# A change to a kernel

A Trainium2 kernel in raw Bass. Each change is traced through the code before it is run; then its result is given, and at the end why.

## The inputs

From the reference program:

~~~python
D_MODEL = 1024
BATCH = 1
SEQ = 1024
DEPTH = 1
CHUNK = 64
MIX_WIDTH = D_MODEL
CONV_WIDTH = MIX_WIDTH // 2
CONV_KERNEL = 31
HGRN_WIDTH = MIX_WIDTH - CONV_WIDTH
HGRN_HEAD_DIM = 128
HGRN_HEADS = HGRN_WIDTH // HGRN_HEAD_DIM
IN_WIDTH = 2 * CONV_WIDTH + 4 * HGRN_WIDTH
D_FF = -(-8 * D_MODEL // (3 * 256)) * 256
N_MOD = 6
EPS = 1e-6
kernel_name = "hymba_conformer_hgrn2_adaln_block"
_drawn_inputs = setup_inputs
def setup_inputs(seed: int = 0) -> dict:
    key = jax.random.key(seed)
    ks = jax.random.split(key, 20)
    nrm = lambda k, shape, s: jax.random.normal(k, shape, jnp.float32) * s
    gain = lambda k, shape: 1.0 + nrm(k, shape, 0.05)
    return {
        "x": nrm(ks[0], (BATCH, SEQ, D_MODEL), 1.0),
        "c": nrm(ks[1], (BATCH, D_MODEL), 1.0),
        "w_ada": nrm(ks[2], (DEPTH, D_MODEL, N_MOD * D_MODEL), D_MODEL ** -0.5),
        "b_ada": nrm(ks[3], (DEPTH, N_MOD * D_MODEL), 0.02),
        "g_pre_mix": gain(ks[4], (DEPTH, D_MODEL)),
        "g_post_mix": gain(ks[5], (DEPTH, D_MODEL)),
        "w_in": nrm(ks[6], (DEPTH, D_MODEL, IN_WIDTH), D_MODEL ** -0.5),
        "conv_w": nrm(ks[7], (DEPTH, CONV_KERNEL, CONV_WIDTH), CONV_KERNEL ** -0.5),
        "conv_b": nrm(ks[8], (DEPTH, CONV_WIDTH), 0.02),
        "conv_ln_g": gain(ks[9], (DEPTH, CONV_WIDTH)),
        "conv_ln_b": nrm(ks[10], (DEPTH, CONV_WIDTH), 0.02),
        "hgrn_lower_bounds": nrm(ks[11], (DEPTH, HGRN_WIDTH), 0.1),
        "hgrn_norm_g": gain(ks[12], (DEPTH, HGRN_HEAD_DIM)),
        "w_out": nrm(ks[13], (DEPTH, MIX_WIDTH, D_MODEL), MIX_WIDTH ** -0.5),
        "g_pre_ffn": gain(ks[14], (DEPTH, D_MODEL)),
        "g_post_ffn": gain(ks[15], (DEPTH, D_MODEL)),
        "w_ffn_in": nrm(ks[16], (DEPTH, D_MODEL, 2 * D_FF), D_MODEL ** -0.5),
        "w_ffn_out": nrm(ks[17], (DEPTH, D_FF, D_MODEL), D_FF ** -0.5),
    }
def setup_inputs(seed=0):
    import zlib
    import numpy as np
    out = dict(_drawn_inputs(seed))
    spreads = {}
    factors = {'conv_b': 6.503, 'conv_ln_g': 2.985, 'conv_ln_b': 8.0, 'hgrn_norm_g': 3.073}
    for name, (base, spread) in spreads.items():
        noise = np.random.default_rng([zlib.crc32(name.encode()), seed]).standard_normal(out[name].shape)
        drawn = base * np.exp(spread * noise) if base else spread * noise
        out[name] = __import__('jax').numpy.asarray(drawn.astype(out[name].dtype))
    for name, factor in factors.items():
        out[name] = (out[name] * factor).astype(out[name].dtype)
    return out
~~~

## The kernel

This version passes the check below. Parts that the changes do not touch are left out, as marked.

~~~python
from contextlib import ExitStack
import concourse.bass as bass
from concourse import mybir
F32 = mybir.dt.float32
F32R = mybir.dt.float32r
BF16 = mybir.dt.bfloat16
I32 = mybir.dt.int32
ALU = mybir.AluOpType
ACT = mybir.ActivationFunctionType
AX_X = mybir.AxisListType.X
ds = bass.ds
P = 128
D = 1024
S = 1024
KT = D // P
TT = S // P
HALF = 512
# ... lines 18 to 42 left out
TAPS_FIRST = [37, 37, 37, 44]
# ... lines 44 to 48 left out
ITEMS = ["a0", "s2", "a1", "s1", "s3", "s4", "b1"]
STEPS = len(ITEMS)
LOADED = ["a0", "b0", "b1", "a1"]
E0 = 2
PAIRS = FB - 1
N_STEPS = 2 * STEPS * PAIRS
A11, S3, A22, A12, S1, S4, S2 = range(7)
OPERAND = [A11, A12, S3, S4, S1, A22, S2]
# ... lines 57 to 61 left out
def weight_places():
    at = {"a0": 0, "b0": 1, "b1": 2, "a1": 3, "s1": 4, "s2": 5, "s4": 6}
    spare = 7
    made = {}
    for e in range(E0, FFT + 1):
        at["s3"] = at["b0"]
        made[e] = at
        at = {"a0": spare, "b0": at["a0"], "b1": at["s2"], "a1": at["a1"], "s1": at["s1"], "s2": at["s3"],
              "s4": at["s4"]}
# ... lines 71 to 74 left out
END_HIGH = [8, 9, WEIGHT_PLACES[FFT - 1]["s1"], 10]
def step_at(e, s):
    return STEPS * (e - E0) + s
# ... lines 78 to 81 left out
class Tally:
    def __init__(self, eng, sem):
        self.eng, self.sem, self.n = eng, sem, 0
    def done(self, instruction):
        instruction.then_inc(self.sem, 1)
        self.n += 1
    def wait(self, behind=0):
        self.eng.wait_ge(self.sem, self.n - behind)
# ... lines 90 to 101 left out
def build(nc, t_in, out):
# ... lines 103 to 110 left out
    with ctx:
# ... lines 112 to 163 left out
        yt, u1, u2a, u2b, s3_raw, t_hi, t_lo, op_hi, op_lo = group([
            ("yt", [P, TT, D], F32), ("u1", [P, HALF], F32), ("u2a", [P, HALF], F32), ("u2b", [P, HALF], F32),
            ("s3_raw", [P, HALF], F32), ("t_hi", [P, 3, 4, HALF], F32R), ("t_lo", [P, 3, 4, HALF], F32R),
            ("op_hi", [P, 7, HALF], F32R), ("op_lo", [P, 7, HALF], F32R)])
        _, t_lo_f, _, gate = group([("before_t_lo_f", [P, TT + 2 + 6, D], F32), ("t_lo_f", [P, 3, 4, HALF], F32),
                                    ("before_gate", [P, 12, HALF], F32), ("gate", [P, D], F32)])
        u2 = (u2a, u2b)
# ... lines 171 to 238 left out
        t_full = sem("t_full")
        t_high = sem("t_high")
        t_ready = sem("t_ready")
# ... lines 242 to 280 left out
        def t_of(half):
            if half == 1:
                return f[:, :]
            first = S - 2 * S // half
            return tt[:, first:first + S // half]
# ... lines 286 to 288 left out
        def quarter(src, k, n):
            return src[k][:, :, n * HALF:(n + 1) * HALF]
        h_hi, h_lo = (ha_hi, hb_hi), (ha_lo, hb_lo)
        def quarter_sum(n):
            return yt[:, 2 * n:2 * n + 2, :].rearrange("p t (a n) -> p (t a) n", a=2)
# ... lines 294 to 316 left out
        def of_sum(e, n):
            return gu_sum, STEPS * (e - E0) + n
        def of_act(e, n):
            return gu_act, 3 * (e - E0) + n
        def of_loaded(k, e):
            return gu_loaded[k][e % 2], 16 * ((e - E0) // 2 + 1)
        def operand_at(bk, n):
            return op_ready, 7 * bk + n + 1
        def u1_ready(e):
            return of_sum(e, 7) if e >= E0 else (conv_u, 2 * e + 2)
        def u2_ready(e):
            return of_sum(e, 5) if e >= E0 else (conv_u, 2 * e + 1)
# ... lines 329 to 334 left out
        def modulated_to(g):
            kt = g % KT
            return full1[:, g % 2, :] if g < KT else quarter_sum(kt // 4)[:, kt % 4, :]
# ... lines 338 to 346 left out
        def _(sp):
# ... lines 348 to 416 left out
            load_half(E0, "a0")
            load_half(E0, "b0")
            apart(sp, (w_split, F0 + 4))
            load_half(E0, "b1")
            load_half(E0, "a1")
# ... lines 422 to 427 left out
            for e in range(E0, FFT):
                for s in range(STEPS):
                    bk, n = divmod(step_at(e, s), 2 * STEPS)
                    if s < 4:
                        if (e, s) == (E0, 0):
# ... lines 433 to 475 left out
        def _(pool):
            me = Tally(pool, pool_self)
            me.done(pool.memset(ident[:, :], 0.0))
            pool.memset(ones[:, :], 1.0).then_inc(consts_ready, 1)
            me.done(pool.memset(masks[:, :, :], 1.0))
            me.wait()
            pool.affine_select(out=ident[:, :], in_=ident[:, :], compare_op=ALU.not_equal, fill=1.0, base=0,
                               pattern=[[-1, P]], channel_multiplier=1).then_inc(consts_ready, 1)
            for n, half in enumerate(HALVES):
                blocks = P // (2 * half)
                m = masks[:, n, :].rearrange("s (b c) -> s b c", c=half)
                me.done(pool.affine_select(out=m, in_=m, compare_op=ALU.is_ge, fill=0.0, base=0,
                                           pattern=[[-2 * half, blocks], [0, half]], channel_multiplier=1))
                me.wait()
                me.done(pool.affine_select(out=m, in_=m, compare_op=ALU.is_ge, fill=0.0, base=half - 1,
                                           pattern=[[2 * half, blocks], [0, half]], channel_multiplier=-1))
            me.wait()
            pool.sem_inc(consts_ready, 1)
            def split(j, loads, free, to=None, after_ring=False):
# ... lines 495 to 498 left out
                me.done(pool.tensor_copy(hi, src))
                me.wait()
# ... lines 501 to 507 left out
            def add_ada(n):
# ... lines 509 to 511 left out
                pool.tensor_tensor(acc[:, :], acc[:, :], ada[:, n % 2, :], ALU.add).then_inc(ada_added, 1)
# ... lines 513 to 533 left out
            def split_plain(g):
# ... lines 535 to 540 left out
                me.done(pool.tensor_copy(w_hi[:, g % WS, :], src))
                me.wait()
# ... lines 543 to 545 left out
            def gu_sums(e, which):
                if which == "s1":
                    pool.wait_ge(*of_loaded("b0", e))
                    apart(pool, of_loaded("b1", e))
                    a, op, b = "b0", ALU.add, "b1"
                elif which == "s2":
                    pool.wait_ge(*of_loaded("a0", e))
                    pool.wait_ge(gu_weight_sum, 4 * (e - E0) + 1)
                    a, op, b = "s1", ALU.subtract, "a0"
                elif which == "s3":
                    a, op, b = "a0", ALU.subtract, "b0"
                else:
                    pool.wait_ge(*of_loaded("a1", e))
                    pool.wait_ge(gu_weight_sum, 4 * (e - E0) + 2)
                    a, op, b = "a1", ALU.subtract, "s2"
                if e == E0:
                    pool.wait_ge(w_used, F0 + 2)
                elif which != "s3":
                    pool.wait_ge(gu_done, step_at(e - 1, {"s1": 3, "s2": 4, "s4": 5}[which]) + 1)
                pool.tensor_tensor(weight_full(e, which), weight_full(e, a), weight_full(e, b), op
                                   ).then_inc(gu_weight_sum, 1)
            def gu_low_part(m):
                if m >= N_STEPS:
                    return
                e, s = E0 + m // STEPS, m % STEPS
# ... lines 571 to 581 left out
            def down_sums(bk, n):
# ... lines 583 to 587 left out
                elif n == 2:
# ... lines 589 to 592 left out
                    i_ = pool.tensor_tensor(total, place_full(10), extra, ALU.add)
# ... lines 594 to 602 left out
                i_.then_inc(down_weight_sum, 1)
            def end_low_part(n):
                pool.wait_ge(end_high, n + 1)
                pool.tensor_tensor(place_part(END_PLACES[n]), place_full(END_PLACES[n]), place_part(END_HIGH[n]),
                                   ALU.subtract).then_inc(end_low, 1)
            def weight_step(e, s):
                m = step_at(e, s)
                bk, n = divmod(m, 2 * STEPS)
                if e + 1 < FFT:
                    if s == 5:
                        gu_sums(e + 1, "s2")
                        gu_sums(e + 1, "s3")
                    if s == 6:
                        gu_sums(e + 1, "s4")
                elif s in (2, 4, 5):
                    for k in {2: (0,), 4: (1, 2), 5: (3,)}[s]:
                        end_low_part(k)
                gu_low_part(m + 2)
                if e + 1 < FFT and s == 4:
                    gu_sums(e + 1, "s1")
                if n in (0, 2, 4, 6):
                    down_sums(bk, n)
                if n % 2 == 0:
                    down_low_part(7 * bk + n // 2 + 1)
            def split_apart(n):
                g = N_IN + n
                split(g, 16 * (g // RAW + 1), None, (wo_hi[:, n - WS, :], wo_lo[:, n - WS, :]))
            pool.wait_ge(pe_slots, HEADS * len(SLOTS))
            pool.wait_ge(act_slots, HEADS * A_HEAD)
            for n in range(WS, N_OUT):
# ... lines 633 to 642 stand in the diff
                    weight_step(e, s)
            for t in range(TILES):
                pool.wait_ge(down_read, N_STEPS * 2 - TILES + t + 1)
                for i, cols in ((TILES + t, slice(0, HALF)), (t, slice(HALF, D))):
                    pool.tensor_tensor(yt[:, i, cols], yt[:, TILES + t, HALF:D], yt[:, i, cols], ALU.subtract
                                       ).then_inc(combined, 1)
            for n, i in enumerate(LAST[:-2]):
                pool.wait_ge(tail_read, TT + n + 1)
                pool.wait_ge(x1_back[i // 2], 16)
                pool.tensor_tensor(x1[:, i, :], x1[:, i, :], last_tmp[:, n % 2, :], ALU.add).then_inc(tail_done, 1)
        @block.scalar
        def _(act):
            me = Tally(act, act_self)
            def root_mean_square(src, junk, col, which, count):
                me.done(act.activation(junk, src, ACT.Square, accum_out=ss[:, which, col:col + 1]))
                me.wait()
                return act.activation(rs[:, which, col:col + 1], ss[:, which, col:col + 1], ACT.Sqrt,
                                      scale=1.0 / count, bias=EPS)
            a = lambda t, n: t.rearrange("l (r c) -> (l r) c", c=P)
            act.dma_start(rows_a[ROW_C:ROW_C + KT, :], a(t_in["c"], KT)).then_inc(c_loaded, 16)
            act.dma_start(rows_a[ROW_BADA:ROW_BADA + 48, :], a(t_in["b_ada"], 48)).then_inc(first_loaded, 16)
            act.dma_start(rows_a[ROW_GPRE1:ROW_GPRE1 + KT, :], a(t_in["g_pre_mix"], KT)).then_inc(first_loaded, 16)
            for row, name, n in ((ROW_GPOST1, "g_post_mix", 8), (ROW_GPRE2, "g_pre_ffn", 8), (ROW_GPOST2, "g_post_ffn", 8),
                                 (ROW_CB, "conv_b", 4), (ROW_LNG, "conv_ln_g", 4),
                                 (ROW_LNB, "conv_ln_b", 4), (ROW_LB, "hgrn_lower_bounds", 4),
                                 (ROW_NG, "hgrn_norm_g", 1)):
                act.dma_start(rows_a[row:row + n, :], a(t_in[name], n)).then_inc(vec_loaded, 16)
            act.dma_start(rows_b[:, :], t_in["conv_w"].rearrange("l j (t c) -> (l j t) c", c=P)).then_inc(vec_loaded, 16)
            act.wait_ge(c_turned, 1)
            act.activation(cond[:, :], bank(7)[:, 0:KT], ACT.Silu).then_inc(cond_ready, 1)
# ... lines 673 to 710 left out
            def evacuate(g):
# ... lines 712 to 724 left out
                elif kind == "f":
# ... lines 726 to 728 left out
                    me.done(act.activation(f[:, :], src, ACT.Sigmoid))
                    act.activation(qk[:, 1, :], src, ACT.Sigmoid, scale=-1.0).then_inc(chunk_evac, 1)
                    me.wait()
# ... lines 732 to 838 left out
            for i in range(TT):
# ... lines 840 to 843 left out
                if i in (4, 5):
                    hi_parts(1, modulated_to, range(4 * (i - 4), 4 * (i - 3)))
            hi_parts(1, modulated_to, range(8, 14))
            act.preload_act_table_set("silu_and_others")
            hi_parts(1, modulated_to, range(14, 16))
# ... lines 849 to 853 left out
            def operand_high(bk, n, src, ready):
                act.wait_ge(*ready)
                if bk:
                    act.wait_ge(down_made, down_at(bk - 1, PRODUCT_OF[n]))
                act.activation(op_hi[:, n, :], src[:, :], ACT.Copy).then_inc(op_high, 1)
            def token_high(n, src, dst):
                act.wait_ge(t_full, n)
                act.activation(dst, src, ACT.Copy).then_inc(t_high, 1)
            def gu_high_part(m):
                if m >= N_STEPS:
                    return
                e, s = E0 + m // STEPS, m % STEPS
                k = ITEMS[s]
                if k in gu_loaded:
                    act.wait_ge(*of_loaded(k, e))
                else:
                    act.wait_ge(gu_weight_sum, 4 * (e - E0) + ("s1", "s2", "s3", "s4").index(k) + 1)
                if m >= 3:
                    act.wait_ge(gu_done, m - 2)
                elif m < 2:
                    act.wait_ge(w_used, F0 + 2)
                else:
                    act.wait_ge(w_used, F0 + 3)
                act.activation(place_part(GU_HIGH[m % 3]), place_full(WEIGHT_PLACES[e][k]), ACT.Copy
                               ).then_inc(gu_high, 1)
# ... lines 879 to 887 left out
                    act.wait_ge(down_weight_sum, 4 * bk + {2: 1, 6: 2, 4: 3, 5: 4}[q])
                if d >= 2:
                    act.wait_ge(down_made, TILES * (d - 1))
                else:
                    act.wait_ge(w_used, F0 + 3 + d)
                act.activation(place_part(DOWN_HIGH[d % 2]), place_full(DOWN_PLACE[q]), ACT.Copy).then_inc(down_high, 1)
            def end_high_part(n):
                act.wait_ge(*of_loaded(LOADED[n], FFT))
                if n == 2:
                    act.wait_ge(gu_done, step_at(FFT - 1, 3) + 1)
                else:
                    act.wait_ge(down_made, down_at(PAIRS - 1, (3, 4, None, 5)[n]))
                act.activation(place_part(END_HIGH[n]), place_full(END_PLACES[n]), ACT.Copy).then_inc(end_high, 1)
            def gate_step(e, s):
                if s == 0:
                    act.wait_ge(gu_done, step_at(e, 0) + 1)
                    if e > E0:
                        act.wait_ge(*of_sum(e - 1, 6))
                    act.activation(p_sum, alpha(e), ACT.Copy).then_inc(gu_act, 1)
                if s == 2:
                    act.wait_ge(gu_done, step_at(e, 2) + 1)
                    act.activation(alpha(e), alpha(e), ACT.Silu).then_inc(gu_act, 1)
                if s == 5:
                    act.wait_ge(*of_sum(e, 4))
                    act.activation(gamma, gamma, ACT.Silu).then_inc(gu_act, 1)
            def operands_behind(e, s):
                bk = e // 2
                if e % 2 == 0:
                    if s == 0 and bk < PAIRS:
                        operand_high(bk, S3, s3_raw, (op_sum, 4 * bk + 1))
# ... lines 918 to 943 stand in the diff
                    gu_high_part(m + 2)
                    if m % 2 == 0:
                        down_high_part(m // 2 + 1)
# ... lines 947 to 956 stand in the diff
                        operand_high(e // 2, A12 if e % 2 else A11, u1, u1_ready(e))
            for n, i in enumerate(LAST):
                act.wait_ge(end_added, n + 1)
                tail_norm(yt[:, i, :], pair[0][:, :], i)
        @block.vector
        def _(dve):
            me = Tally(dve, dve_self)
            dve.wait_ge(vec_turned, 1)
            dve.tensor_copy(vec[:, 0:ROWS_FIRST], bank(7)[:, 0:ROWS_FIRST]).then_inc(vec_ready, 1)
            dve.wait_ge(vec_ready, 1)
            me.done(dve.tensor_scalar(scale_bias[:, :], vec[:, ROW_BADA + KT:ROW_BADA + 2 * KT], 1.0, None, ALU.add))
            def other_vectors():
                dve.wait_ge(vec_turned, 2)
                me.done(dve.tensor_copy(vec[:, ROWS_FIRST:ROWS], bank(7)[:, ROWS_FIRST:ROWS]))
                me.done(dve.tensor_copy(conv_w_col[:, :], bank(7)[:, P:P + TAPS * CT]))
                me.wait()
                lbv = vec[:, ROW_LB:ROW_LB + HEADS]
                dve.tensor_tensor(lb_tmp[:, 0, :], lbv, lbv, ALU.subtract).then_inc(vec_ready, 1)
            def lower_bounds():
                dve.wait_ge(cond_ready, 2)
                me.done(dve.reciprocal(lb_tmp[:, 2, :], lb_tmp[:, 1, :]))
                me.wait()
                me.done(dve.tensor_tensor(lb_tmp[:, 3, :], lb_tmp[:, 1, :], lb_tmp[:, 2, :], ALU.mult))
                me.wait()
                me.done(dve.tensor_tensor(lb_tmp[:, 2, :], lb_tmp[:, 3, :], lb_tmp[:, 3, :], ALU.subtract))
                me.wait()
                dve.tensor_scalar(one_less_lb[:, :], lb_tmp[:, 2, :], -1.0, 1.0, ALU.mult, ALU.add).then_inc(vec_ready, 1)
            def normalise(dst, src, col, which):
                me.done(dve.reciprocal(rs[:, which, col:col + 1], rs[:, which, col:col + 1]))
                me.wait()
                return dve.tensor_scalar(dst, src, rs[:, which, col:col + 1], None, ALU.mult)
            def sum_rows(b, rows):
                for j in rows:
# ... lines 990 to 995 left out
                    else:
                        me.wait(behind=1)
                        i_ = dve.scalar_tensor_tensor(out=dst, in0=src, scalar=cond[:, j:j + 1], in1=dst,
                                                      op0=ALU.mult, op1=ALU.add)
                    me.done(i_)
                if rows[-1] == KT - 1:
                    me.wait()
                    dve.tensor_tensor(acc0[:, b % 2, 0, :], acc0[:, b % 2, 0, :], acc0[:, b % 2, 1, :], ALU.add
                                      ).then_inc(acc_ready, 1)
            def scale_shift(kt):
                dve.wait_ge(mod0_summed, kt + 1)
                sums = bank(4 + 2 * (kt % 2))
                dve.scalar_tensor_tensor(out=gs[:, 0, kt:kt + 1], in0=sums[:, 1:2], scalar=scale_bias[:, kt:kt + 1],
                                         in1=vec[:, ROW_GPRE1 + kt:ROW_GPRE1 + kt + 1], op0=ALU.add, op1=ALU.mult)
                dve.tensor_tensor(mod[:, kt:kt + 1], sums[:, 0:1], vec[:, ROW_BADA + kt:ROW_BADA + kt + 1], ALU.add
# ... lines 1011 to 1063 left out
            def modulate(call, full, groups):
                def lo(g):
                    kt, half = turn_group(g)
                    dve.wait_ge(hi_ready, 16 * call + g + 1)
                    cols = slice(half * HALF, (half + 1) * HALF)
                    hi = (ha_hi if kt < 4 else hb_hi)[:, kt % 4, cols]
                    dve.tensor_tensor((ha_lo if kt < 4 else hb_lo)[:, kt % 4, cols], full(g), hi,
                                      ALU.subtract).then_inc(h_ready, 1)
                for g in groups:
                    kt, half = turn_group(g)
                    if g % 2 == 0:
                        dve.wait_ge(turned, 16 * call + g + 1)
                        if g >= 2:
                            dve.wait_ge(h_ready, 16 * call + g - 1)
                        dve.tensor_scalar(full(g), bank(4 * call + g % 4), gs[:, call, kt:kt + 1],
                                          mod[:, 24 * call + kt:24 * call + kt + 1], ALU.mult, ALU.add
                                          ).then_inc(full_ready, 1)
                    if g > groups[0]:
                        lo(g - 1)
                lo(groups[-1])
            dve.wait_ge(h_ready, 16)
            me.done(dve.memset(u[:, 0:TAPS - 1], 0.0))
            me.wait()
# ... lines 1087 to 1094 left out
            def tap(n):
# ... lines 1096 to 1105 left out
                else:
                    dve.wait_ge(tap_done, n - 1)
                    i_ = dve.scalar_tensor_tensor(out=dst, in0=src, scalar=w, in1=dst, op0=ALU.mult, op1=ALU.add)
                i_.then_inc(tap_done, 1)
            def taps(period, piece):
# ... lines 1111 to 1115 left out
                else:
# ... lines 1117 to 1119 left out
                    done = TAPS_FIRST[period - 1]
                    a, b = ((piece + x) * (2 * TAPS - done) // length for x in (0, 1))
                    base = 2 * TAPS * (period - 1) + done
                for n in range(base + a, base + b):
                    tap(n)
            def block_product(half):
                src = t_of(half).rearrange("p (b s) -> p b s", s=2)
                me.done(dve.tensor_tensor(t_of(2 * half), src[:, :, 0], src[:, :, 1], ALU.mult))
# ... lines 1128 to 1141 left out
            def dve_slot(t, n):
# ... lines 1143 to 1147 left out
                if SLOTS[n] == "M":
                    dve.tensor_tensor(mod[:, (t + 2) * KT:(t + 3) * KT], src[:, 0:KT],
                                      vec[:, ROW_BADA + (t + 2) * KT:ROW_BADA + (t + 3) * KT], ALU.add
# ... lines 1151 to 1159 left out
                elif SLOTS[n] == "S":
                    me.wait()
# ... lines 1162 to 1174 left out
                else:
                    me.wait()
                    for c in range(4 * half, 4 * half + (3 if half else 4)):
                        cs = src[:, c % 4 * P:(c % 4 + 1) * P]
                        if c == 0:
                            me.done(dve.tensor_copy(state[:, 1, :], cs))
                        else:
                            me.wait()
                            me.done(dve.scalar_tensor_tensor(out=state[:, c + 1, :], in0=state[:, c, :],
                                                             scalar=t_of(P)[:, c:c + 1], in1=cs,
                                                             op0=ALU.mult, op1=ALU.add))
                    me.wait()
                    dve.sem_inc(dve_slots, 1)
            def ln_sum(t):
# ... lines 1189 to 1191 left out
                dve.tensor_tensor(ln_sum_[:, :], y4[:, 0, :] if t == 1 else ln_sum_[:, :], y4[:, t, :], ALU.add
                                  ).then_inc(ln_added, 1)
            def centre(t):
                dve.scalar_tensor_tensor(out=y4[:, t, :], in0=pair[2][:, :], scalar=-1.0 / (CT * P), in1=y4[:, t, :],
                                         op0=ALU.mult, op1=ALU.add).then_inc(ln_dve, 1)
            def add_square(t):
# ... lines 1198 to 1200 left out
                dve.tensor_tensor(ln_sum_sq[:, :], ln_sq[:, 0, :] if t == 1 else ln_sum_sq[:, :], ln_sq[:, t % 2, :], ALU.add
# ... lines 1202 to 1213 left out
            def split_head(n):
# ... lines 1215 to 1217 left out
                me.done(dve.tensor_copy(hb_hi[:, kt % 4, :], ot[:, n, :]))
                me.wait()
                dve.tensor_tensor(hb_lo[:, kt % 4, :], ot[:, n, :], hb_hi[:, kt % 4, :], ALU.subtract).then_inc(mix_lo, 1)
            for period in range(5):
                for piece in range(0 if period else 16, 40 if period < 4 else 32):
# ... lines 1223 to 1231 left out
                    if period == 4 and piece == 18:
                        dve.wait_ge(*bank_freed(3, M_SLOT))
                        dve.scalar_tensor_tensor(out=gs[:, 1, :], in0=mod[:, 32:40], scalar=1.0,
                                                 in1=vec[:, ROW_GPRE2:ROW_GPRE2 + KT], op0=ALU.add, op1=ALU.mult
# ... lines 1236 to 1248 left out
            dve.wait_ge(act_slots, HEADS * A_HEAD)
            dve.wait_ge(*chunk_freed(N_IN - 1))
            dve.wait_ge(mix_ready, 3)
            dve.tensor_tensor(ot[:, 3, :], ot[:, 3, :], og[:, :], ALU.mult).then_inc(mix_ready, 1)
            dve.wait_ge(ggb_pe, 1)
            dve.tensor_copy(ggb[:, :], pair[3][:, :]).then_inc(ggb_ready, 1)
            for t in range(CT):
                mix_low(3 + t, y4[:, t, :])
            mix_low(7, ot[:, 3, :])
            def scaled_product(i, src, dst, count, gain=ggb):
                dve.wait_ge(tail_ss, count)
                me.done(dve.reciprocal(rs[:, 1, i:i + 1], rs[:, 1, i:i + 1]))
                me.wait()
                dve.scalar_tensor_tensor(out=dst, in0=src, scalar=rs[:, 1, i:i + 1], in1=gain[:, :],
                                         op0=ALU.mult, op1=ALU.mult).then_inc(tail_read, 1)
            def residual(i):
                scaled_product(i, out_pair(i)[:, :], tail_tmp[:, 1, :], i + 1)
                dve.wait_ge(tail_read, i + 1)
                dve.wait_ge(x1_loaded[i // 2], 16)
                dve.tensor_tensor(x1[:, i, :], x1[:, i, :], tail_tmp[:, 1, :], ALU.add).then_inc(tail_done, 1)
            def next_norm(i):
                dve.wait_ge(x1_ss, i + 1)
                if i >= 4:
                    dve.wait_ge(turned, 16 + 8)
                normalise(xs[:, i % 4, :], x1[:, i, :], i, 3).then_inc(xs_ready, 1)
            for i in range(TT):
                residual(i)
                if i in (4, 5):
                    modulate(1, modulated_to, range(4 * (i - 4), 4 * (i - 3)))
# ... lines 1278 to 1284 stand in the diff
                for dst, cols in ((u2[e], slice(HALF, S)), (u1, slice(0, HALF))):
                    dve.tensor_tensor(dst[:, :], gate[:, cols], gu_pair(e, 1)[:, cols], ALU.mult).then_inc(conv_u, 1)
            def operand_low(bk, n, src):
                dve.wait_ge(op_high, 7 * bk + n + 1)
                dve.tensor_tensor(op_lo[:, n, :], src[:, :], op_hi[:, n, :], ALU.subtract).then_inc(op_ready, 1)
            def operand_sum(e, n):
                bk = e // 2
                if n == S3:
                    dve.wait_ge(*u1_ready(e))
                    if bk:
                        dve.wait_ge(*operand_at(bk - 1, S2))
                    i_ = dve.tensor_tensor(s3_raw[:, :], u1[:, :], u2a[:, :], ALU.subtract)
                elif n == S1:
                    dve.wait_ge(*u2_ready(e))
                    dve.wait_ge(*operand_at(bk, S3))
                    i_ = dve.tensor_tensor(u2a[:, :], u2a[:, :], u2b[:, :], ALU.add)
                elif n == S2:
                    i_ = dve.tensor_tensor(s3_raw[:, :], u2b[:, :], s3_raw[:, :], ALU.subtract)
                else:
                    dve.wait_ge(op_sum, 4 * bk + 3)
# ... lines 1305 to 1312 stand in the diff
                dve.wait_ge(t_high, count)
                dve.tensor_tensor(lo, full, hi, ALU.subtract).then_inc(t_ready, 1)
            def gu_op(e, n, dst, in0, in1, op):
                dve.tensor_tensor(dst, in0, in1, op).then_inc(gu_sum, 1)
            def gu_step(e, s):
                v = u2[e % 2][:, :]
                if s in (1, 3, 4, 5, 6):
                    dve.wait_ge(gu_done, step_at(e, s) + 1)
                if s == 1:
                    dve.wait_ge(*of_act(e, 1))
                    gu_op(e, 1, p_sum, p_sum, beta(e), ALU.add)
                if s == 3:
                    dve.wait_ge(*of_sum(e, 1))
                    if e % 2 == 0:
                        dve.wait_ge(*operand_at(e // 2 - 1, S1))
                    gu_op(e, 2, v, p_sum, gamma, ALU.add)
                if s == 4:
                    dve.wait_ge(*of_sum(e, 2))
                    gu_op(e, 3, v, v, delta, ALU.add)
                if s == 5:
                    gu_op(e, 4, gamma, p_sum, gamma, ALU.add)
                if s == 6:
                    dve.wait_ge(*(operand_at(e // 2, S3) if e % 2 else operand_at(e // 2 - 1, S4)))
                    gu_op(e, 6, u1[:, :], p_sum, delta, ALU.add)
                    dve.wait_ge(*of_act(e, 2))
                    dve.wait_ge(*of_sum(e, 6))
                    gu_op(e, 7, u1[:, :], u1[:, :], alpha(e), ALU.mult)
            def gated_second(e):
                v = u2[e % 2][:, :]
                dve.wait_ge(*of_act(e, 3))
                gu_op(e, 5, v, v, gamma, ALU.mult)
            def tile_sum(k):
                d, t = divmod(k, TILES)
                bk, q = divmod(d, 7)
                made = {1: yt[:, t, 0:HALF], 3: yt[:, t, HALF:D], 5: yt[:, TILES + t, 0:HALF]}
                dst = made[q] if q in made else yt[:, TILES + t, HALF:D]
                dve.wait_ge(down_made, k + 1)
                if bk == 0 and q in (0, 1, 3, 5):
                    i_ = dve.tensor_copy(dst, bank(4 + t))
                else:
                    i_ = dve.tensor_tensor(dst, dst, bank(4 + t), ALU.add)
                i_.then_inc(down_read, 1)
            def tile_sums(m):
                tile_sum(2 * m)
                tile_sum(2 * m + 1)
            def operands_behind(e, s):
                bk = e // 2
                if e % 2 == 0:
                    if s == 0:
# ... lines 1362 to 1373 stand in the diff
                if s == 2:
                    operand_low(bk, S4, u1)
            dve.wait_ge(h_ready, 32)
            quarter_full(quarter_sum(3), 0, 0)
            conv_product(0)
            operand_low(0, A11, u1)
            operand_sum(0, S3)
            operand_low(0, S3, s3_raw)
            me.wait()
            difference(quarter_sum(3), quarter_sum(0), quarter_sum(3))
            difference(quarter_sum(0), quarter_sum(1), quarter_sum(0))
            dve.wait_ge(t_full, 1)
# ... lines 1386 to 1401 stand in the diff
                    if s == 6 and e % 2:
                        if e < FFT - 1:
                            operand_sum(e, S1)
                            operand_sum(e, S2)
                        operand_low(e // 2, A22, u2b)
                    gu_step(e, s)
                    if s == 6 and e % 2 == 0 and e // 2 < PAIRS:
                        operand_sum(e, S3)
                    operands_behind(e - 1, s)
# ... lines 1411 to 1418 stand in the diff
            dve.wait_ge(ggb_pe, 2)
            def end_add(n):
                i = LAST[n]
                dve.wait_ge(end_made, n + 1)
                dve.wait_ge(combined, 2 * (n % TILES + 1))
                dve.tensor_tensor(yt[:, i, :], yt[:, i, :], pair[2 + n % 2][:, :], ALU.add).then_inc(end_added, 1)
            def fused(n):
                i = LAST[n]
                dve.wait_ge(end_added, n + 1)
                me.done(dve.tensor_tensor(pair[2 + n % 2][:, :], yt[:, i, :], pair[1][:, :], ALU.mult))
            def fused_end(n, parts):
                i = LAST[n]
                dve.wait_ge(tail_ss, TT + n + 1)
                me.done(dve.reciprocal(rs[:, 1, i:i + 1], rs[:, 1, i:i + 1]))
                me.wait()
                dve.wait_ge(x1_back[i // 2], 16)
                for cols in parts:
                    dve.scalar_tensor_tensor(out=x1[:, i, cols], in0=pair[2 + n % 2][:, cols], scalar=rs[:, 1, i:i + 1],
                                             in1=x1[:, i, cols], op0=ALU.mult, op1=ALU.add).then_inc(last_done, 1)
            for n in range(TT):
                end_add(n)
                if 0 < n < TT - 1:
                    if n >= 3:
                        dve.wait_ge(tail_done, TT + n - 2)
                    scaled_product(LAST[n - 1], yt[:, LAST[n - 1], :], last_tmp[:, (n - 1) % 2, :], TT + n, pair[1])
                if n == TT - 2:
                    fused(n)
            fused_end(TT - 2, [slice(0, D)])
            fused(TT - 1)
            fused_end(TT - 1, [slice(0, HALF), slice(HALF, D)])
        @block.tensor
        def _(pe):
# ... lines 1451 to 1472 left out
            def mod_sums(kt):
# ... lines 1474 to 1476 left out
                for s_ in range(2):
                    first = s_ * 2 * P + kt % 2 * P
                    i_ = pe.matmul(bank(4 + 2 * (kt % 2))[:, s_:s_ + 1], acc0[:, kt // 2 % 2, 0, first:first + P],
# ... lines 1480 to 1531 left out
            def split_product(dst, slot, w_cols, x_hi, x_lo, first, last):
                wh, wl = w_hi[:, slot, w_cols], w_lo[:, slot, w_cols]
                steps = [(wh, x_hi), (wh, x_lo), (wl, x_hi)]
                for s_, (w, x) in enumerate(steps):
                    for half in range(2):
                        cols = slice(half * HALF, (half + 1) * HALF)
                        i_ = pe.matmul(dst[:, cols], w, x[:, cols], start=first and s_ == 0, stop=last and s_ == 2)
# ... lines 1539 to 1632 left out
            def token_product(dst, x_hi, x_lo, wh, wl, first, last):
                for s_, (x, w) in enumerate([(x_hi, wh), (x_hi, wl), (x_lo, wh)]):
                    for half in range(2):
                        cols = slice(half * HALF, (half + 1) * HALF)
                        i_ = pe.matmul(dst[:, cols], x, w[:, cols], start=first and s_ == 0, stop=last and s_ == 2)
# ... lines 1638 to 1681 left out
                hi, lo = (ha_hi, ha_lo) if kt < 4 else (hb_hi, hb_lo)
                w = slice(kt * P, (kt + 1) * P)
                wh, wl = w_hi[:, slot, w], w_lo[:, slot, w]
                for s_, (a, x) in enumerate([(wh, hi), (wh, lo), (wl, hi)]):
                    i_ = pe.matmul(dst[:, cols], a, x[:, kt % 4, cols], start=kt == 0 and s_ == 0,
                                   stop=kt == KT - 1 and s_ == 2)
                return i_
            def gate_up(e):
                for n in range(2):
                    g = chunk_at("GU"[n], e)
                    pe.wait_ge(w_split, g + 1)
                    project(gu_pair(e, n), g % WS).then_inc(w_used, 1)
            def gu_product(e, s):
                m = step_at(e, s)
                dst = (alpha(e), beta(e), alpha(e), gamma, delta, gamma, delta)[s]
                x_hi, x_lo = ((quarter(h_hi, 0, 0), quarter(h_lo, 0, 0)), (t_hi[:, 0, :, :], t_lo[:, 0, :, :]),
                              (quarter(h_hi, 1, 0), quarter(h_lo, 1, 0)), (quarter(h_hi, 0, 1), quarter(h_lo, 0, 1)),
                              (t_hi[:, 1, :, :], t_lo[:, 1, :, :]), (quarter(h_hi, 1, 1), quarter(h_lo, 1, 1)),
                              (t_hi[:, 2, :, :], t_lo[:, 2, :, :]))[s]
                wh, wl = place_part(GU_HIGH[m % 3]), place_part(WEIGHT_PLACES[e][ITEMS[s]])
                pe.wait_ge(gu_low, m + 1)
                if (e, s) == (E0, 0):
                    pe.wait_ge(gate_silu, 1)
                    pe.wait_ge(conv_u, 2)
                if s == 1 and e > E0:
                    pe.wait_ge(*of_sum(e - 1, 7))
                if s == 2:
                    pe.wait_ge(*of_act(e, 1))
                if s == 5:
                    pe.wait_ge(*of_sum(e, 2))
# ... lines 1712 to 1718 stand in the diff
                        i_ = pe.matmul(dst, a[:, w], x[:, n, :], start=s in (0, 1, 3, 4) and n == 0 and s_ == 0,
                                       stop=n == 3 and s_ == 2, skip_group_check=True)
                i_.then_inc(gu_done, 1)
            def down_tile(k):
                d, t = divmod(k, TILES)
                bk, q = divmod(d, 7)
                if t == 0:
                    pe.wait_ge(down_low, d + 1)
                    pe.wait_ge(*operand_at(bk, OPERAND[q]))
                if k == 0:
                    pe.wait_ge(gate_silu, 2)
                    pe.wait_ge(conv_u, 4)
                if k >= TILES:
                    pe.wait_ge(down_read, k - TILES + 1)
                tokens = slice(t * P, (t + 1) * P)
                hi, lo = op_hi[:, OPERAND[q], tokens], op_lo[:, OPERAND[q], tokens]
                wh, wl = place_part(DOWN_HIGH[d % 2]), place_part(DOWN_PLACE[q])
                for s_, (x, w) in enumerate([(hi, wh), (hi, wl), (lo, wh)]):
                    i_ = pe.matmul(bank(4 + t), x, w, start=q % 2 == 0 and s_ == 0, stop=s_ == 2, skip_group_check=True)
                i_.then_inc(down_made, 1)
            def end_tile(m):
                i = LAST[m]
                if m == 0:
                    pe.wait_ge(end_low, TILES)
                    pe.wait_ge(*operand_at(PAIRS, A22))
                if m == TILES:
                    pe.wait_ge(*operand_at(PAIRS, A12))
                if m < 2:
                    pe.wait_ge(down_read, 2 * N_STEPS - 2 + 2 * m)
# ... lines 1748 to 1750 left out
                for n, at in enumerate((S3, A22) if i >= TILES else (A11, A12)):
# ... lines 1752 to 1780 left out
            for e in range(E0, FFT):
# ... lines 1782 to 1810 left out
~~~

## The check

Each version is built for the chip and then run in the instruction-level simulator with its race detector on. The run must end, and the outputs must be finite and agree with the reference within bounds. A version can fail by a data race, a semaphore race, a deadlock, NaN or inf, wrong values, a read of memory that it has not written, or a refusal by the build. The simulator fills memory that was never written with NaN and refuses most reads of bytes that still belong to an earlier tile.

## Change 1, to the kernel above

~~~diff
--- before.py
+++ after.py
@@ -633,10 +633,11 @@
                 split_apart(n)
             for g in range(F0, F0 + len(PLAIN)):
                 split_plain(g)
-            for which in ("s1", "s2", "s3", "s4"):
+            for which in ("s1", "s2", "s3"):
                 gu_sums(E0, which)
             gu_low_part(0)
             down_low_part(0)
+            gu_sums(E0, "s4")
             gu_low_part(1)
             for e in range(E0, FFT):
                 for s in range(STEPS):
@@ -918,26 +919,27 @@
                     elif s == 0:
                         operand_high(bk, S3, u2a, u2_ready(e))
                     return
-                if s == 0:
+                first = 0 if e >= E0 else 2
+                if s == first:
                     operand_high(bk, S1, u2a, (op_sum, 4 * bk + 2))
                     operand_high(bk, S4, u1, (op_sum, 4 * bk + 4))
-                if s == 1:
+                if s == first + 1:
                     operand_high(bk, S2, s3_raw, (op_sum, 4 * bk + 3))
             act.wait_ge(h_ready, 32)
             silu_gate(0)
             operand_high(0, A11, u1, u1_ready(0))
             operand_high(0, S3, s3_raw, (op_sum, 1))
+            gu_high_part(0)
             silu_gate(1)
             act.wait_ge(x1_stored, 16 * TT)
-            token_high(2, quarter_sum(0), t_hi[:, 1, :, :])
             token_high(3, quarter_sum(1), t_hi[:, 0, :, :])
-            gu_high_part(0)
             down_high_part(0)
             gu_high_part(1)
+            token_high(2, quarter_sum(0), t_hi[:, 1, :, :])
             act.wait_ge(w_used, F0 + 4)
             token_high(1, quarter_sum(3), quarter(h_hi, 0, 1))
+            operand_high(0, A12, u1, u1_ready(1))
             operand_high(0, A22, u2b, u2_ready(1))
-            operand_high(0, A12, u1, u1_ready(1))
             for e in range(E0, FFT):
                 for s in range(STEPS):
                     m = step_at(e, s)
@@ -947,10 +949,13 @@
                     if e == FFT - 1 and s in (2, 4, 5):
                         for k in {2: (0,), 4: (1, 2), 5: (3,)}[s]:
                             end_high_part(k)
+                    if e == E0:
+                        gate_step(e, s)
                     operands_behind(e - 1, s)
-                    if (e, s) == (E0, 1):
+                    if (e, s) == (E0, 0):
                         token_high(4, t_lo_f[:, 2, :, :], t_hi[:, 2, :, :])
-                    gate_step(e, s)
+                    if e > E0:
+                        gate_step(e, s)
                     if s == 6:
                         if e % 2:
                             operand_high(e // 2, A22, u2b, u2_ready(e))
@@ -1278,7 +1283,11 @@
                 if i != 4:
                     for n in (4, 5) if i == 5 else (i,):
                         next_norm(n)
-            modulate(1, modulated_to, range(8, 16))
+            def quarter_full(dst, k, half):
+                me.done(dve.tensor_tensor(dst, quarter(h_hi, k, half), quarter(h_lo, k, half), ALU.add))
+            modulate(1, modulated_to, range(8, 12))
+            quarter_full(quarter_sum(2), 1, 0)
+            modulate(1, modulated_to, range(12, 16))
             def conv_product(e):
                 dve.wait_ge(gate_silu, e + 1)
                 dve.wait_ge(w_used, chunk_at("U", e) + 1)
@@ -1305,8 +1314,6 @@
                     dve.wait_ge(*operand_at(bk, A12))
                     i_ = dve.tensor_tensor(u1[:, :], s3_raw[:, :], u1[:, :], ALU.subtract)
                 i_.then_inc(op_sum, 1)
-            def quarter_full(dst, k, half):
-                me.done(dve.tensor_tensor(dst, quarter(h_hi, k, half), quarter(h_lo, k, half), ALU.add))
             def difference(dst, a, b):
                 dve.tensor_tensor(dst, a, b, ALU.subtract).then_inc(t_full, 1)
             def token_low(count, lo, full, hi):
@@ -1362,12 +1369,20 @@
                         operand_low(bk, A11, u1)
                         operand_low(bk, S3, s3_raw if bk < PAIRS else u2a)
                     return
-                if s == 0:
-                    if e > 1:
-                        operand_low(bk, A12, u1)
-                    else:
+                if e < E0:
+                    if s == 1:
                         operand_sum(e, S1)
                         operand_sum(e, S2)
+                        operand_sum(e, S4)
+                    if s == 2:
+                        operand_low(bk, S1, u2a)
+                    if s == 3:
+                        operand_low(bk, S4, u1)
+                    if s == 4:
+                        operand_low(bk, S2, s3_raw)
+                    return
+                if s == 0:
+                    operand_low(bk, A12, u1)
                     operand_sum(e, S4)
                 if s == 1:
                     operand_low(bk, S1, u2a)
@@ -1386,16 +1401,12 @@
             difference(quarter_sum(1), quarter_sum(1), quarter_sum(3))
             dve.wait_ge(x1_stored, 16 * TT)
             dve.wait_ge(turned, 32)
-            token_low(1, t_lo[:, 1, :, :], quarter_sum(0), t_hi[:, 1, :, :])
-            token_low(2, t_lo[:, 0, :, :], quarter_sum(1), t_hi[:, 0, :, :])
-            quarter_full(t_lo_f[:, 2, :, :], 1, 0)
-            me.wait()
+            token_low(1, t_lo[:, 0, :, :], quarter_sum(1), t_hi[:, 0, :, :])
             dve.wait_ge(t_full, 3)
-            difference(t_lo_f[:, 2, :, :], t_lo_f[:, 2, :, :], quarter_sum(1))
+            difference(t_lo_f[:, 2, :, :], quarter_sum(2), quarter_sum(1))
             conv_product(1)
+            operand_low(0, A12, u1)
             token_low(3, quarter(h_lo, 0, 1), quarter_sum(3), quarter(h_hi, 0, 1))
-            operand_low(0, A22, u2b)
-            operand_low(0, A12, u1)
             for e in range(E0, FFT):
                 for s in range(STEPS):
                     m = step_at(e, s)
@@ -1411,8 +1422,11 @@
                     tile_sums(m)
                     if s == 5:
                         gated_second(e)
-                    if s == 2 and e % 2 == 0:
+                    if s == 2 and e % 2 == 0 and e > E0:
                         operand_low(e // 2 - 1, S2, s3_raw)
+                    if (e, s) == (E0, 0):
+                        operand_low(0, A22, u2b)
+                        token_low(2, t_lo[:, 1, :, :], quarter_sum(0), t_hi[:, 1, :, :])
                     if (e, s) == (E0, 2):
                         token_low(4, t_lo[:, 2, :, :], t_lo_f[:, 2, :, :], t_hi[:, 2, :, :])
             operand_low(PAIRS, A12, u1)
@@ -1712,7 +1726,7 @@
                 if s == 6:
                     pe.wait_ge(*of_sum(e, 3))
                 if e == E0 and s in (1, 3, 4, 6):
-                    pe.wait_ge(t_ready, {1: 2, 3: 3, 4: 3, 6: 4}[s])
+                    pe.wait_ge(t_ready, {1: 1, 3: 2, 4: 3, 6: 4}[s])
                 for n in range(4):
                     w = slice(n * P, (n + 1) * P)
                     for s_, (a, x) in enumerate([(wh, x_hi), (wh, x_lo), (wl, x_hi)]):
~~~

### Trace

1. Hunks, in order.
- Pool: `gu_sums(E0, "s4")` moves behind `down_low_part(0)`; touches weight places, `gu_weight_sum`.
- ScalarE `operands_behind`: for e=1 the S1/S4 highs go to s=2, S2 to s=3; `op_high`.
- ScalarE prologue: `gu_high_part(0)` before `silu_gate(1)`; `token_high` order 3, 2, 1; A12 high before A22.
- ScalarE loop: `gate_step` first at E0; `token_high(4)` at s=0.
- VectorE: new `quarter_full(quarter_sum(2), 1, 0)` inside the last `modulate`; writes `yt[:, 4:6]`.
- VectorE: old definition of `quarter_full` removed.
- VectorE `operands_behind`: for e=1 sums at s=1, lows at s=2, 3, 4; `op_sum`, `op_ready`.
- VectorE prologue: `token_low` order 1, 3; difference reads `quarter_sum(2)`; A12 low first.
- VectorE loop: A22 low and `token_low(2)` at (E0,0); S2 low at s=2 only for e>E0.
- TensorE: `t_ready` thresholds become 1, 2, 3, 4.

2. `t_high` and `t_ready`. Do the counts still name the right data? ScalarE increments: `t_hi[0]` gives 1, `t_hi[1]` gives 2, `quarter(h_hi,0,1)` gives 3, `t_hi[2]` gives 4. VectorE waits 1 for `t_lo[0]`, 3 for `quarter(h_lo,0,1)`, 2 for `t_lo[1]`, 4 for `t_lo[2]`; each matches. `t_ready` then counts `t_lo[0]`=1, quarter=2, `t_lo[1]`=3, `t_lo[2]`=4. `gu_product` reads `t[0]` at s=1 (wait 1), the quarter at s=3 (wait 2), `t[1]` at s=4 (wait 3), `t[2]` at s=6 (wait 4). All four agree.

3. The A12/A22 swap. The constants are A22=2, A12=3, so waits are 3 for A22 and 4 for A12, while increments now come A11=1, S3=2, A12=3, A22=4. Does a wait pass too early?
- `operand_low(0, A12)` waits `op_high` 4, so both highs are done. The A22 high needs `conv_u` 3, given by `conv_product(1)`, which precedes this low on VectorE; no cycle.
- `operand_low(0, A22)` waits 3, but VectorE has already passed 4.
- `down_tile` q=1 (A12, k=4) waits `op_ready` 4, reached after both lows. q=5 (A22) waits 3, but q=3 has earlier waited for 6.
- The S4 sum waits `operand_at(0, A12)`=4 before overwriting `u1`; both readers of `u1` have finished.
Each semaphore has one incrementing engine, and every swapped wait is equal or stronger.

4. The new `quarter_full`. It reads `hb_hi` and `hb_lo`, columns 0:512. `turn_group` is left out; `modulated_to` gives kt=g%8 with g<8 the first half, so groups 4 to 7 write these bytes. `lo(7)` brings `h_ready` to 24. In `modulate(…, range(8, 12))`, g=10 waits `h_ready` 16+10-1=25, and `lo` waited `hi_ready` for each high part. The reads are ordered. Operands are SBUF, f32r in and f32 out, on VectorE, and the output shape `[P,4,512]` matches. The tally increment is covered by `me.wait()` before the differences, so `difference(t_lo_f[2], quarter_sum(2), quarter_sum(1))` reads written data; the value equals the old in-place form. The removed block took one `me.wait()` with it, which guarded only the removed `quarter_full`; `t_full` 3, `x1_stored` and `turned` 32 remain.

5. What else lives under `yt[:, 4:6]` at that moment? The other overlay groups are left out. The printed offsets put `yt` at 0–32 KiB, `t_hi` at 40–64, `t_lo` at 64–88. The waits `x1_stored` and `turned` 32 stand directly before the `t_hi`/`t_lo` writes, which points to `x1` and `xs` lying there. All residuals and `next_norm` calls precede the write. No printed line shows another user of 16–24 KiB.

6. Later writers of `yt`. `tile_sums(0)` has k=0,1, q=0 and writes `yt[:, 4:6, 512:1024]`. Is the difference's read over? `operand_low(0, A12)` waits `op_high` 4, which follows `conv_u` 3, an increment issued after the difference on a queue the Trainium skill (PSUM page) calls strict FIFO. `quarter_sum(0)` is now read at (E0,0) by `token_low(2)`. It is first overwritten at m=2 (k=4,5, q=1, `yt[:, 0:2, 0:512]`). At s=1 VectorE waits on its own `op_sum` 3, issued after `token_low(2)`, which orders it. ScalarE's read is covered by `t_high` 2. m=1 writes `yt[:, 6:8]`, after `token_low(3)` and the same chain of waits.

7. Pool. `s4` reads `a1` and `s2` and waits `of_loaded("a1")` and `gu_weight_sum` 2; counts stay s1=1, s2=2, s3=3, s4=4. New neighbours: `s3` reads `a0` right before `gu_low_part(0)`, and `s4` reads `s2` right before `gu_low_part(1)`. The body of `gu_low_part` is left out. These are read-then-write on the same partitions; the Trainium skill (GPSIMD Engine Reference) warns of instructions that read partitions a different core wrote, which is not the case here, so the warning does not settle this pair. `down_low_part(0)` needs `down_high_part(0)`, whose printed waits (`w_used` F0+3) do not involve `s4`.

8. `gu_high_part(0)` moved early. It keeps `of_loaded("a0")` and `w_used` F0+2; `a0` is loaded before `apart(sp, (w_split, F0+4))`. `gu_product(E0,0)` may start sooner and waits `gate_silu` 1 and `conv_u` 2. Tile k=0 waits `gate_silu` 2 and `conv_u` 4 for banks 4–7, so the pair for e=1 sits in those banks, apart from the gate products.

9. Loop at e=2, for cycles.
- s=0: ScalarE does `gu_high_part(2)`, `down_high_part(1)`, `gate_step` (`gu_done` 1), `token_high(4)` (`t_full` 4, from the prologue). VectorE waits `down_made` 1, 2, which need only `op_ready` 1; then A22 low gives 4.
- s=1: VectorE sums: S1 waits `op_ready` 2, gives `op_sum` 2; S2 gives 3; S4 waits 3 and `op_ready` 4, gives 4.
- s=2: ScalarE waits `gu_done` 2, `down_made` 4, `gu_done` 3, then highs S1=5, S4=6. VectorE's S1 low waits 5. TensorE's s=2 needs `of_act(e,1)`; tiles up to k=7 need `down_read` 4 at most, already given. TensorE's issue order is left out.
- s=3: `gu_step` waits `op_ready` 5 before writing `u2a`; S4 low gives 6; ScalarE S2 high gives 7.
- s=4: S2 low gives 7; the `e > E0` guard prevents a second increment.
- s=6: the `u1` write waits 6, the S3 sum waits 7. Tiles k=12 (6), k=16 (5), k=24 (7) are served.
For e=3 and the last e, `first`=0 and the paths are as before, with block 1 starting at count 8. `op_lo[5:7]` at 112–116 KiB overlays `gate`, last read by `conv_product(1)` well before s=3.

10. Weighing. All counts are consistent and no cycle appears in the printed lines. The riskiest new access is the early write to `quarter_sum(2)`: its inputs are closed by `dve.wait_ge(h_ready, 16 * call + g - 1)` at g=10, its output by `me.wait()`; an unseen overlay would make it a data race, possible but not shown. The forecast is a pass.

Verdict before the run: it passes the check (chance of passing: 72 in 100).

### Result

The version passed the check. It also gave the right result on a Trainium2 chip.

## Why change 1 passed

A near version failed with a data race:

~~~text
RaceCondition: Single-core race (core 0)
READ(t_hi) without proper synchronization with prior op WRITE(t_hi) which is Activation instruction #303, but this READ is only synchronized with Activation instructions through #302.
Prior Instruction I-2544 : ACT Activation wait:S[t_full]>=3 out=[dt.float32r@t_hi_set:[[6144, 128], [1, 2048]]] in=[dt.float32@yt_set+2048:[[8192, 128], [1, 2048]], 0, 1, 0] func=ActivationFunctionType.Copy  update:S[t_high]++1
[cut]
~~~

From that version to this one:

~~~diff
--- before.py
+++ after.py
@@ -933,8 +933,8 @@
             silu_gate(1)
             act.wait_ge(x1_stored, 16 * TT)
-            token_high(2, quarter_sum(0), t_hi[:, 1, :, :])
+            token_high(3, quarter_sum(1), t_hi[:, 0, :, :])
             down_high_part(0)
             gu_high_part(1)
-            token_high(3, quarter_sum(1), t_hi[:, 0, :, :])
+            token_high(2, quarter_sum(0), t_hi[:, 1, :, :])
             act.wait_ge(w_used, F0 + 4)
             token_high(1, quarter_sum(3), quarter(h_hi, 0, 1))
@@ -1402,5 +1402,5 @@
             dve.wait_ge(x1_stored, 16 * TT)
             dve.wait_ge(turned, 32)
-            token_low(1, t_lo[:, 1, :, :], quarter_sum(0), t_hi[:, 1, :, :])
+            token_low(1, t_lo[:, 0, :, :], quarter_sum(1), t_hi[:, 0, :, :])
             dve.wait_ge(t_full, 3)
             difference(t_lo_f[:, 2, :, :], quarter_sum(2), quarter_sum(1))
@@ -1427,5 +1427,5 @@
                     if (e, s) == (E0, 0):
                         operand_low(0, A22, u2b)
-                        token_low(2, t_lo[:, 0, :, :], quarter_sum(1), t_hi[:, 0, :, :])
+                        token_low(2, t_lo[:, 1, :, :], quarter_sum(0), t_hi[:, 1, :, :])
                     if (e, s) == (E0, 2):
                         token_low(4, t_lo[:, 2, :, :], t_lo_f[:, 2, :, :], t_hi[:, 2, :, :])
~~~

The weak place is the renumbering of `t_high` and `t_ready`. The rule comes from the code: these semaphores only count, so each threshold names data by issue order: the counts that `token_low` waits for must agree with the order of `token_high`, and the table in `gu_product` with the order of `token_low`. TensorE's step s=1 reads `t_hi[:, 0, :, :]` and `t_lo[:, 0, :, :]` behind `pe.wait_ge(t_ready, {1: 1, 3: 2, 4: 3, 6: 4}[s])`, so the first `t_ready` increment must belong to slot 0. It does: `token_high(3, quarter_sum(1), t_hi[:, 0, :, :])` is ScalarE's first `t_high` increment, and `token_low(1, t_lo[:, 0, :, :], ...)` waits `t_high` 1 and gives `t_ready` 1.

The near version kept slot 1 first, as the original kernel did, where threshold 2 at s=1 covered both slots. There the first increment stands for slot 1, and slot 0's `token_low(2, ...)` comes third, in the loop. The message names the unordered write: I-2544, a Copy with `wait:S[t_full]>=3` from `yt_set+2048` (`quarter_sum(1)`) into `t_hi_set` at offset 0, Activation #303, while the reader is synchronized only through #302. The reader's line is cut. The diff leaves the thresholds unchanged, and slot 0 of `t_hi` has two printed readers: `token_low(2, ...)` waits `t_high` 2, the increment of this very write, which leaves the s=1 matmul, whose only wait on `t_high` or `t_ready` is for `t_ready` 1. That version on a chip: not run.

The trace in hindsight. Step 2 decided it: it matched all four `t_high` and `t_ready` counts to their slots, the place where the near version raced. Step 3's closing claim that every swapped wait is equal or stronger is false: the A22 waits stay at 3 while A22 is now the fourth increment, so they are weaker and hold only through the earlier waits for 4 and 6 that step 3 itself lists. Step 9 overstates that `down_made` 1 and 2 need only `op_ready` 1: tile k=0 also waits `down_low` 1, `gate_silu` 2 and `conv_u` 4. Steps 4 (`turn_group`), 5 (overlays under `yt[:, 4:6]`), 7 (`gu_low_part`), 8 (banks for e=1) and 9 (TensorE order) rested on left-out lines or inference. The pass settles those doubts for this run. Step 10 ranked `quarter_sum(2)` riskiest; the shown failure lay in step 2's counts.

To carry over. When producers on a counting semaphore are reordered or a threshold is lowered, list the increments in issue order with the slot each one stands for, then check every waiter's number against the slot it reads, along the whole chain of engines.
